# A change to a kernel

A Trainium2 kernel in Tile for eight cores. Each change is traced through the code before it is run; then its result is given, and at the end why.

## The inputs

From the reference program:

~~~python
D_MODEL = 1024
BATCH = 1
SEQ = 1024
DEPTH = 2
GRID_W = 64
CTX_LEN = 256
N_MIXERS = 2
MIXER_ATTN = 0
MIXER_POOL = 1
N_HEADS = 8
HEAD_DIM = 64
V_DIM = 2 * HEAD_DIM
QK_WIDTH = N_HEADS * 2 * HEAD_DIM
V_WIDTH = N_HEADS * V_DIM
ROPE_BASE = 10000.0
ROPE_PAIRS_PER_AXIS = HEAD_DIM // 4
POOL_WINDOWS = (2, 4, 8, 16)
N_POOL_GROUPS = len(POOL_WINDOWS)
POOL_GROUP = D_MODEL // N_POOL_GROUPS
D_FF = -(-8 * D_MODEL // (3 * 256)) * 256
Q_BLOCK = 128
ALPHA = (2.0 * DEPTH) ** 0.25
BETA = (8.0 * DEPTH) ** -0.25
LN_EPS = 1e-5
N_MOD = 6
N_ATTN_LAYERS = (DEPTH + 1) // 2
N_POOL_LAYERS = DEPTH // 2
kernel_name = "hybrid_diffattn_pool_dit_backbone"
_drawn_inputs = setup_float32
def setup_float32(seed: int = 0) -> dict:
    key = jax.random.key(0)
    ks = jax.random.split(key, 16)
    D = D_MODEL
    f32 = jnp.float32
    return {
        "x": jax.random.normal(ks[0], (BATCH, SEQ, D), f32),
        "c": jax.random.normal(ks[1], (BATCH, D), f32),
        "ctx": jax.random.normal(ks[2], (BATCH, CTX_LEN, D), f32),
        "c_ctx": jax.random.normal(ks[3], (D,), f32),
        "w_mod": jax.random.normal(ks[4], (DEPTH, D, N_MOD * D), f32) * (0.5 * D ** -0.5),
        "b_mod": jax.random.normal(ks[5], (DEPTH, N_MOD * D), f32) * 0.01,
        "ln_g": 1.0 + 0.02 * jax.random.normal(ks[6], (DEPTH, 2, D), f32),
        "ln_b": 0.02 * jax.random.normal(ks[7], (DEPTH, 2, D), f32),
        "attn_w_qkv": jax.random.normal(ks[8], (N_ATTN_LAYERS, D, QK_WIDTH + QK_WIDTH + V_WIDTH), f32) * D ** -0.5,
        "attn_lambda": 0.1 * jax.random.normal(ks[9], (N_ATTN_LAYERS, 4, HEAD_DIM), f32),
        "attn_subln_g": 1.0 + 0.02 * jax.random.normal(ks[10], (N_ATTN_LAYERS, V_DIM), f32),
        "attn_w_o": jax.random.normal(ks[11], (N_ATTN_LAYERS, V_WIDTH, D), f32) * (V_WIDTH ** -0.5 * BETA),
        "pool_w": jax.random.normal(ks[12], (N_POOL_LAYERS, N_POOL_GROUPS, POOL_GROUP, POOL_GROUP), f32) * (POOL_GROUP ** -0.5 * BETA),
        "pool_scale": 0.5 + 0.05 * jax.random.normal(ks[13], (N_POOL_LAYERS, D), f32),
        "ffn_w_in": jax.random.normal(ks[14], (DEPTH, D, 2 * D_FF), f32) * D ** -0.5,
        "ffn_w_out": jax.random.normal(ks[15], (DEPTH, D_FF, D), f32) * (D_FF ** -0.5 * BETA),
    }
def setup_float32(seed=0):
    import zlib
    import numpy as np
    out = dict(_drawn_inputs(seed))
    spreads = {}
    factors = {'ctx': 5.329, 'b_mod': 8.0, 'attn_lambda': 8.0, 'attn_subln_g': 33.722, 'pool_scale': 8.0}
    for name, (base, spread) in spreads.items():
        noise = np.random.default_rng([zlib.crc32(name.encode()), seed]).standard_normal(out[name].shape)
        drawn = base * np.exp(spread * noise) if base else spread * noise
        out[name] = __import__('jax').numpy.asarray(drawn.astype(out[name].dtype))
    for name, factor in factors.items():
        out[name] = (out[name] * factor).astype(out[name].dtype)
    return out
def setup_inputs():
    return {k: jnp.asarray(v).astype(jnp.bfloat16) for k, v in setup_float32(0).items()}
~~~

## The kernel

This version passes the check below. Parts that the changes do not touch are left out, as marked.

~~~python
import math
import ml_dtypes
import numpy as np
import concourse.bass as bass
from concourse import mybir
BF = mybir.dt.bfloat16
F32 = mybir.dt.float32
I32 = mybir.dt.int32
ACT = mybir.ActivationFunctionType
ALU = mybir.AluOpType
AX = mybir.AxisListType
GROUPS = [list(range(8))]
ALPHA = math.sqrt(2.0)
EPS = 1e-5
FSH = 352
FT = (0, 128, 224)
NT = (5, 3)
def input_shard_spec():
    ax = ("core_a", "core_b", "hbm")
    return {"w_mod": (None, ax, None), "c": (None, ax), "c_ctx": (ax,)}
def _bf(a):
    return np.ascontiguousarray(a).astype(ml_dtypes.bfloat16)
def _tables():
# ... lines 24 to 29 left out
    t["cos"] = _bf(np.tile(np.cos(ang), (4, 1)))
    t["sin"] = _bf(np.tile(np.sin(ang), (4, 1)))
    perm = np.zeros((128, 128))
# ... lines 33 to 57 left out
        cols = full[:, :, [r * 128 + q for q in d1rows]]
# ... lines 59 to 74 left out
def kernel(tc, ins, outs):
    nc = tc.nc
    T = {k: nc.inline_tensor(v, name="tbl_" + k) for k, v in _tables().items()}
    T = {k: v[:] for k, v in T.items()}
    ins = {k: v[:] for k, v in ins.items()}
    pid = nc.sync.partition_id()
    sy = nc.sync
    SYNC = mybir.DependencyInfo(mybir.DependencyClass.Sync, mybir.DependencyReason.DATA)
    chain = []
    def ld(out, in_):
        d = sy.dma_start(out=out, in_=in_)
        if len(chain) >= 4:
            tc.add_manual_dep(d.ins, chain[-4].ins.name, SYNC, reason="queue depth")
        chain.append(d)
    def lds(out, in_):
        sy.dma_start(out=out, in_=in_)
    def bcast(vec, n):
        return vec.unsqueeze(0).broadcast_to((128, n))
    with tc.sbuf_pool(name="cst", bufs=1) as P, tc.psum_pool(name="ps", bufs=1) as PS:
        def ps1(tag, shape, dt=F32, name="ps"):
            return PS.tile(shape, dt, name=name + tag, tag=tag, bufs=2)
        def ps2(shape, dt=F32, name="psz"):
            return PS.tile(shape, dt, name=name, tag="z", bufs=2)
        def zpair(name):
            return [ps2([128, 512], name=name) for _ in range(2)]
        win, wout = [], []
        def loadw(L, pool):
            wi = pool.tile([128, 2, 8, FSH], BF, name=f"win{L}")
# ... lines 103 to 106 left out
            w2 = pool.tile([128, 3, 1024], BF, name=f"wout{L}")
# ... lines 108 to 114 left out
        E = E_ctx.__enter__()
        wma = E.tile([128, 2048], BF, name="wma")
        cc2 = P.tile([128, 2], BF, name="cc2")
        nc.scalar.dma_start(out=cc2[:, 0:1], in_=ins["c"].rearrange("o d -> d o"))
        nc.scalar.dma_start(out=cc2[:, 1:2], in_=ins["c_ctx"].unsqueeze(1))
        ident = P.tile([128, 128], BF, name="ident")
        nc.scalar.dma_start(out=ident[:], in_=T["ident"][:, :])
        for i in range(2):
            ld(wma[:, i * 1024:(i + 1) * 1024], ins["w_mod"][0, :, i * 1024:(i + 1) * 1024])
        mhalf = P.tile([128, 1], F32, name="mhalf")
        nc.vector.memset(mhalf[:], -0.5)
        rows0 = E.tile([128, 128], BF, name="rows0")
        nc.vector.memset(rows0[:], 0.0)
        rows = E.tile([128, 128], BF, name="rows")
        nc.vector.memset(rows[:], 0.0)
        def ldrows(t, r0, n, src):
            lds(t[r0:r0 + n, :], src.rearrange("(a b) -> a b", b=128))
        ldrows(rows0, 0, 16, ins["b_mod"][0, 0:2048])
        wqkv = E.tile([128, 3, 8, 128], BF, name="wqkv")
        wq_src = ins["attn_w_qkv"][0].rearrange("(k p) c -> p k c", p=128)
        def ldqkv(i):
            for k in range(2):
                ld(wqkv[:, i, 4 * k:4 * k + 4, :], wq_src[:, 4 * k:4 * k + 4, bass.ds(pid * 128 + i * 1024, 128)])
        xs = E.tile([128, 8, 1024], BF, name="xs")
        xv = ins["x"].rearrange("o (j p) d -> p (o j) d", p=128)
        for q in range(8):
            ld(xs[:, q, :], xv[:, q, :])
        ldqkv(1)
        perm = E.tile([128, 128], BF, name="perm")
        lds(perm[:], T["perm"][:, :])
        ldqkv(0)
        cos = E.tile([128, 1024], BF, name="cos")
        ld(cos[:], T["cos"][:, :])
        sin = E.tile([128, 1024], BF, name="sin")
        ld(sin[:], T["sin"][:, :])
        ldqkv(2)
        cs = E.tile([128, 2, 1024], BF, name="cs")
        for q in range(2):
            ld(cs[:, q, :], ins["ctx"].rearrange("o (j p) d -> p (o j) d", p=128)[:, q, :])
        ldrows(rows, 16, 16, ins["b_mod"][0, 3072:5120])
        ldrows(rows, 32, 8, ins["b_mod"][1, 1024:2048])
        ldrows(rows, 40, 16, ins["b_mod"][1, 3072:5120])
        ldrows(rows, 56, 8, ins["ln_g"][0, 0])
        ldrows(rows, 64, 8, ins["ln_b"][0, 0])
        ldrows(rows, 72, 8, ins["ln_g"][0, 1])
        ldrows(rows, 80, 8, ins["ln_g"][1, 0])
        ldrows(rows, 88, 8, ins["ln_b"][1, 0])
        ldrows(rows, 96, 1, ins["attn_subln_g"][0])
        lamv = E.tile([128, 256], BF, name="lamv")
        lds(lamv[:], bcast(ins["attn_lambda"].flatten(), 256))
        gbias = E.tile([8, 512], BF, name="gbias")
        for i in range(4):
            o_ = 2048 + 3072 * (i % 2)
            lds(gbias[2 * i:2 * i + 2, :], ins["b_mod"][i // 2, o_:o_ + 1024].rearrange("(a b) -> a b", b=512))
        gsel = P.tile([64, 8, 128], BF, name="gsel")
        lds(gsel[:], T["gsel"].rearrange("p (j q) -> p j q", j=8))
        wmg = E.tile([128, 4, 1024], BF, name="wmg")
        for i in range(4):
            ld(wmg[:, i, :], ins["w_mod"][i // 2, :, 2048 + 3072 * (i % 2):3072 + 3072 * (i % 2)])
        wo = P.tile([128, 8, 1024], BF, name="wo")
        for h in range(4):
            ld(wo[:, h, :], ins["attn_w_o"][0].rearrange("(h e) d -> e h d", e=128)[:, h, :])
        wmb = E.tile([128, 5, 1024], BF, name="wmb")
# ... lines 178 to 182 left out
        xown = [P.tile([80, 1024], BF, name="xown0"), P.tile([48, 1024], BF, name="xown1")]
        ld(xown[0][:], ins["x"][0, bass.ds(pid * 128, 80), :])
        ld(xown[1][:], ins["x"][0, bass.ds(pid * 128 + 80, 48), :])
        loadw(0, P)
        def exchange(dst, src, **kw):
            with tc.collective(replica_groups=GROUPS, shared_outs=[dst], sems=1) as cc:
                (recv,) = cc.sems
                n = cc.remote_dma_broadcast_einops(dst, src, remote_sem=recv, **kw)
                cc.wait_inc(recv, n, acquire=[dst])
        scv = P.tile([128, 2], BF, name="scv")
        silu = nc.scalar.activation(scv[:], cc2[:], ACT.Silu)
        pm = ps1("S", [128, 32], name="pm")
        for j in range(16):
            nc.tensor.matmul(pm[:, 2 * j:2 * j + 2], wma[:, j * 128:(j + 1) * 128], scv[:], start=True, stop=True)
        mpart = E.tile([128, 32], F32, name="mpart")
        nc.vector.tensor_copy(mpart[:], pm[:])
        mall = E.tile([128, 8, 32], F32, name="mall")
        exchange(mall[:], mpart[:], repeat="R p c -> S p R c")
        pre = nc.scalar.preload_act_table_set("natural_log_exp_and_others")
        tc.add_manual_dep(pre.ins, silu.ins.name, mybir.DependencyInfo(mybir.DependencyClass.NoSync, mybir.DependencyReason.DATA), reason="table order")
        colp0 = ps1("S", [128, 128], BF, name="colp0")
        nc.tensor.transpose(colp0[:], rows0[:], ident[:])
        cols0 = P.tile([128, 16], F32, name="cols0")
        nc.vector.tensor_copy(cols0[:], colp0[:, 0:16])
        nc.vector.tensor_scalar(cols0[:, 8:16], cols0[:, 8:16], 1.0, None, op0=ALU.add)
        mod1 = P.tile([128, 16, 2], F32, name="mod1")
        nc.vector.tensor_reduce(out=mod1[:].rearrange("p a b -> p (a b)"), in_=mall[:].rearrange("p r c -> p c r"), axis=AX.X, op=ALU.add)
        nc.vector.tensor_tensor(mod1[:], mod1[:], cols0[:].unsqueeze(2).broadcast_to((128, 16, 2)), op=ALU.add)
        xT = E.tile([128, 8, 1024], BF, name="xT")
        cT = E.tile([128, 8, 256], BF, name="cT")
        bk = [ps2([128, 1024], BF, name="xz")[:] for _ in range(2)] + [ps1(tg, [128, 1024], BF, name="xb")[:] for tg in ("st", "st", "m", "m", "S", "S")]
        for j in range(8):
            for k in range(8):
                nc.tensor.transpose(bk[k][:, j * 128:(j + 1) * 128], xs[:, j, k * 128:(k + 1) * 128], ident[:])
        def modulate(o, i, k, v):
            if k % 2 == 0:
                nc.scalar.activation(o, i, ACT.Identity, bias=mod1[:, k, v:v + 1], scale=mod1[:, 8 + k, v:v + 1])
            else:
                nc.vector.tensor_scalar(o, i, mod1[:, 8 + k, v:v + 1], mod1[:, k, v:v + 1], op0=ALU.mult, op1=ALU.add)
        for k in range(8):
            modulate(xT[:, k, :].rearrange("p (t j a) -> p j t a", t=8, j=8), bk[k].rearrange("p (j t a) -> p j t a", j=8, t=8), k, 0)
        qA = P.tile([128, 1024], BF, name="qA")
        qB = P.tile([128, 1024], BF, name="qB")
        kA = P.tile([128, 1280], BF, name="kA")
        kB = P.tile([128, 1280], BF, name="kB")
# ... lines 228 to 231 left out
        vaug = P.tile([128, 10, 129], BF, name="vaug")
        nc.gpsimd.memset(vaug[:, :, 128:129], 1.0)
        def rope(i, halves, dstA, dstB):
            for k in range(8):
                for h in range(2):
                    nc.tensor.matmul(halves[h], wqkv[:, i, k, :], xT[:, k, h * 512:(h + 1) * 512], start=(k == 0), stop=(k == 7))
            raw = E.tile([128, 1024], BF, name="raw", tag="raw", bufs=2)
            t1 = E.tile([128, 1024], BF, name="t1", tag="t1", bufs=1)
            t2 = E.tile([128, 1024], BF, name="t2", tag="t2", bufs=1)
            for h in range(2):
                hs = slice(h * 512, (h + 1) * 512)
                nc.scalar.copy(raw[:, hs], halves[h])
            return raw, t1, t2, dstA, dstB
        def rope2(raw, t1, t2, dstA, dstB):
            for h in range(2):
                hs = slice(h * 512, (h + 1) * 512)
                pr = ps1("S", [128, 512], name="prps")
                nc.tensor.matmul(pr[:], perm[:], raw[:, hs], start=True, stop=True)
                nc.vector.tensor_tensor(t1[:, hs], raw[:, hs], cos[:, hs], op=ALU.mult)
                nc.vector.tensor_tensor(t2[:, hs], pr[:], sin[:, hs], op=ALU.mult)
                nc.vector.tensor_tensor(dstA[0:64, hs], t1[0:64, hs], t2[0:64, hs], op=ALU.add)
                nc.vector.tensor_tensor(dstB[64:128, hs], t1[64:128, hs], t2[64:128, hs], op=ALU.add)
        kz = zpair("kps")
        rk = rope(1, [kz[0][:], kz[1][:]], kA, kB)
        qz = [ps1("m", [128, 512], name="qps") for _ in range(2)]
        rq = rope(0, [qz[0][:], qz[1][:]], qA, qB)
        rope2(*rk)
        for kk in range(2):
            cb = ps1("st", [128, 4, 256], BF, name="cb")
            for k4 in range(4):
                for j in range(2):
                    nc.tensor.transpose(cb[:, k4, j * 128:(j + 1) * 128], cs[:, j, (kk * 4 + k4) * 128:(kk * 4 + k4 + 1) * 128], ident[:])
            for k4 in range(4):
                modulate(cT[:, kk * 4 + k4, :], cb[:, k4, :], kk * 4 + k4, 1)
        rope2(*rq)
        ps = ps1("m", [128, 256], name="kcps")
        for k in range(8):
            nc.tensor.matmul(ps[:], wqkv[:, 1, k, :], cT[:, k, :], start=(k == 0), stop=(k == 7))
        nc.scalar.copy(kA[0:64, 1024:1280], ps[0:64, :])
        nc.scalar.copy(kB[64:128, 1024:1280], ps[64:128, :])
        def vproj(t):
            ps = ps1("m", [128, 128], name="vps")
            for k in range(8):
                lhs = xT[:, k, t * 128:(t + 1) * 128] if t < 8 else cT[:, k, (t - 8) * 128:(t - 7) * 128]
                nc.tensor.matmul(ps[:], lhs, wqkv[:, 2, k, :], start=(k == 0), stop=(k == 7))
            nc.scalar.copy(vaug[:, t, 0:128], ps[:])
        gall = P.tile([64, 512], BF, name="gall")
        grow = P.tile([128, 4, 1024], BF, name="grow")
        def gates():
            scvz = E.tile([128, 8, 8], BF, name="scvz")
            nc.vector.memset(scvz[:], 0.0)
            nc.vector.tensor_copy(scvz[:].rearrange("p a b -> p (a b)")[:, 0:64:9], scv[:, 0:1].broadcast_to((128, 8)))
            pg = ps2([8, 512], name="pg")
            for j in range(8):
                nc.tensor.matmul(pg[:], scvz[:, j, :], wmg[:, j // 2, (j % 2) * 512:(j % 2 + 1) * 512], start=(j == 0), stop=(j == 7))
            gp = E.tile([8, 512], BF, name="gp")
            nc.vector.scalar_tensor_tensor(gp[:], gbias[:], 0.125, pg[:], op0=ALU.mult, op1=ALU.add)
            exchange(gall[:], gp[:], repeat="R p c -> S (R p) c")
        def gate_row(i):
            for h in range(2):
                pgb = ps2([128, 512], name="pgb")
                nc.tensor.matmul(pgb[:], gsel[:, 2 * i + h, :], gall[:], start=True, stop=True)
                nc.scalar.mul(grow[:, i, h * 512:(h + 1) * 512], pgb[:], 1.0 / ALPHA)
        def scale_wo():
            for h in (4, 5, 6, 7, 0, 1, 2, 3):
                if h >= 4:
                    for hh in range(2):
                        hs = slice(hh * 512, (hh + 1) * 512)
                        nc.gpsimd.tensor_tensor(wo[:, h, hs], wo[:, h, hs], grow[:, 0, hs], op=ALU.mult)
                else:
                    nc.vector.tensor_tensor(wo[:, h, :], wo[:, h, :], grow[:, 0, :], op=ALU.mult)
        lt = E.tile([128, 2, 64], F32, name="lt")
        lv = lamv[:].rearrange("p (a b e) -> p a b e", a=2, b=2)
        nc.vector.tensor_tensor(lt[:], lv[:, :, 0, :], lv[:, :, 1, :], op=ALU.mult)
        ls = P.tile([128, 2], F32, name="ls")
        nc.vector.tensor_reduce(out=ls[:], in_=lt[:], axis=AX.X, op=ALU.add)
        le = P.tile([128, 2], F32, name="le")
        nc.scalar.activation(le[:], ls[:], ACT.Exp)
        nlam = P.tile([128, 1], F32, name="nlam")
        nc.vector.tensor_tensor(nlam[:], le[:, 1:2], le[:, 0:1], op=ALU.subtract)
        nc.vector.tensor_scalar(nlam[:], nlam[:], -0.2, None, op0=ALU.add)
        mpart2 = P.tile([128, 40], F32, name="mpart2")
        mall2 = P.tile([128, 8, 40], F32, name="mall2")
        cols = P.tile([128, 128], F32, name="cols")
        subg = P.tile([128, 1], F32, name="subg")
        colp = ps1("m", [128, 128], BF, name="colp")
        nc.tensor.transpose(colp[:], rows[:], ident[:])
        nc.vector.tensor_copy(cols[:], colp[:])
        nc.vector.tensor_scalar(subg[:], cols[:, 96:97], 0.8, None, op0=ALU.mult)
        def mods():
            pm2 = ps2([128, 40], name="pm2")
            for j in range(40):
                nc.tensor.matmul(pm2[:, j:j + 1], wmb[:, j // 8, (j % 8) * 128:(j % 8 + 1) * 128], scv[:, 0:1], start=True, stop=True)
            nc.vector.tensor_copy(mpart2[:], pm2[:])
            exchange(mall2[:], mpart2[:], repeat="R p c -> S p R c")
        oT = [P.tile([128, 8, 16 * n], BF, name=f"oT{i}") for i, n in enumerate(NT)]
        oR = [P.tile([128, 8, 16 * n], BF, name=f"oR{i}") for i, n in enumerate(NT)]
        qs, ks = (qB, qA), (kB, kA)
        rsl = (slice(64, 128), slice(0, 64))
        row = (slice(0, 1), slice(64, 65))
        nms = []
        for t in range(3):
            nms.append(P.tile([128, 2, 64], BF, name=f"nm{t}"))
            nc.gpsimd.memset(nms[t][:], 0.0)
        epst = P.tile([128, 1], F32, name="epst")
        nc.vector.memset(epst[:], EPS)
        mxs, pts, avs, oos = {}, {}, {}, {}
        def score_slot(t, kk):
            qsl = slice(t * 128, (t + 1) * 128)
            if kk == 0:
                mxs[t] = P.tile([128, 2, 3], F32, name="mx", tag="mx", bufs=3)
            mx = mxs[t]
            if kk < 4:
                g, h = divmod(kk, 2)
                S = ps1("S", [128, 512], name="S")
                nc.tensor.matmul(S[:], qs[g][:, qsl], ks[g][:, h * 512:(h + 1) * 512], start=True, stop=True)
                nc.vector.tensor_reduce(out=mx[:, g, h:h + 1], in_=S[:], axis=AX.X, op=ALU.max)
            else:
                S = ps1("S", [128, 2, 256], name="S")
                for g in range(2):
                    nc.tensor.matmul(S[:, g, :], qs[g][:, qsl], ks[g][:, 1024:1280], start=True, stop=True)
                nc.vector.tensor_reduce(out=mx[:, :, 2], in_=S[:], axis=AX.X, op=ALU.max)
                nc.vector.tensor_reduce(out=nms[t % 3][:, :, 0:1], in_=mx[:], axis=AX.X, op=ALU.max, negate=True)
        def put_max(t):
            qsl = slice(t * 128, (t + 1) * 128)
            nmT = ps1("S", [128, 128], BF, name="nmT")
            nc.tensor.transpose(nmT[:], nms[t % 3][:].rearrange("p a b -> p (a b)"), ident[:])
            for g in range(2):
                nc.scalar.copy(qs[g][row[g], qsl], nmT[row[g], :])
        def prob_slot(t, kk):
            qsl = slice(t * 128, (t + 1) * 128)
            if kk == 0:
                pts[t] = P.tile([128, 20, 128], BF, name="pt", tag="pt", bufs=2)
            st = ps1("st", [128, 4, 128], name="st")
            for k4 in range(4):
                g, kt = divmod(kk * 4 + k4, 10)
                nc.tensor.matmul(st[:, k4, :], ks[g][:, kt * 128:(kt + 1) * 128], qs[g][:, qsl], start=True, stop=True)
            nc.scalar.activation(pts[t][:, 4 * kk:4 * kk + 4, :], st[:], ACT.Exp, scale=0.125)
        def mix_slot(t, kk):
            if kk == 0:
                avs[t] = ps1("m", [128, 512], name="av")
            av = avs[t][:, 0:258].rearrange("p (g e) -> p g e", g=2)
            for i in range(4 * kk, 4 * kk + 4):
                g, kt = divmod(i, 10)
                nc.tensor.matmul(av[:, g, :], pts[t][:, i, :], vaug[:, kt, :], start=(kt == 0), stop=(kt == 9))
        def finish_slot(t, kk):
            av = avs[t][:, 0:258].rearrange("p (g e) -> p g e", g=2)
            if kk == 0:
                rc = P.tile([128, 2], F32, name="rc", tag="rc", bufs=2)
                nc.vector.reciprocal(rc[:], av[:, :, 128])
                o1 = P.tile([128, 128], F32, name="o1", tag="o1", bufs=2)
                nc.vector.tensor_scalar(o1[:], av[:, 0, 0:128], rc[:, 0:1], nlam[:, 0:1], op0=ALU.mult, op1=ALU.mult)
                oos[t] = P.tile([128, 128], F32, name="oo", tag="oo", bufs=2)
                nc.vector.scalar_tensor_tensor(oos[t][:], av[:, 1, 0:128], rc[:, 1:2], o1[:], op0=ALU.mult, op1=ALU.add)
            elif kk == 1:
                sq = P.tile([128, 128], F32, name="sq", tag="sq", bufs=2)
                ss = P.tile([128, 1], F32, name="ss", tag="ss", bufs=2)
                nc.scalar.activation(sq[:], oos[t][:], ACT.Square, accum_out=ss[:])
                rs_ = P.tile([128, 1], F32, name="rs_", tag="rs_", bufs=2)
                nc.scalar.activation(rs_[:], ss[:], ACT.Ln, bias=epst[:, 0:1], scale=1.0 / 128)
                nc.scalar.activation(rs_[:], rs_[:], ACT.Exp, scale=-0.5)
                oos[t] = (oos[t], rs_)
            elif kk == 2:
                oo, rs_ = oos[t]
                on = P.tile([128, 128], BF, name="on", tag="on", bufs=2)
                nc.vector.tensor_scalar(on[:], oo[:], rs_[:, 0:1], None, op0=ALU.mult)
                oos[t] = on
            elif kk == 3:
                tp = avs[t][:, 384:448].bitcast(BF)
                nc.tensor.transpose(tp, oos[t][:], ident[:])
                ci, tt = (0, t) if t < 5 else (1, t - 5)
                nc.scalar.mul(oT[ci][:, :, tt * 16:(tt + 1) * 16], tp.rearrange("p (s a) -> p s a", s=8), subg[:, 0:1])
        def round_(t):
            for kk in range(5):
                if 0 <= t + 3 < 8:
                    score_slot(t + 3, kk)
                if 0 <= t - 1 < 8:
                    finish_slot(t - 1, kk)
                if 0 <= t + 1 < 8:
                    prob_slot(t + 1, kk)
                if kk == 2 and 0 <= t + 2 < 8:
                    put_max(t + 2)
                if 0 <= t < 8:
                    mix_slot(t, kk)
        def norm(z, n):
            st = P.tile([128, 2, 6], F32, name="bst", tag="bst", bufs=2)
            for h in range(2):
                nc.vector.bn_stats(st[0:n, h, :], z[h][0:n])
            mv = P.tile([128, 2], F32, name="mv", tag="mv", bufs=2)
            nc.vector.bn_aggr(mv[0:n], st[0:n].rearrange("p a b -> p (a b)"))
            rstd = P.tile([128, 1], F32, name="rstd", tag="rstd", bufs=2)
            vv = P.tile([128, 2], F32, name="vv", tag="vv", bufs=2)
            v, w = vv[0:n, 0:1], vv[0:n, 1:2]
            r = rstd[0:n]
            nc.vector.tensor_scalar(v, mv[0:n, 1:2], EPS / (ALPHA * ALPHA), 256.0, op0=ALU.add, op1=ALU.mult)
            nc.vector.tensor_scalar(r.bitcast(I32), v.bitcast(I32), -0.5, float(0x5F3759DF), op0=ALU.mult, op1=ALU.add)
            for c in (3.0, 12.0):
                nc.vector.scalar_tensor_tensor(w, r, v, r, op0=ALU.mult, op1=ALU.mult)
                nc.vector.scalar_tensor_tensor(r, w, -c, r, op0=ALU.add, op1=ALU.mult)
            nmr = P.tile([128, 1], F32, name="nmr", tag="nmr", bufs=2)
            nc.vector.scalar_tensor_tensor(nmr[0:n], mv[0:n, 0:1], -1.0, r, op0=ALU.mult, op1=ALU.mult)
            t = P.tile([128, 1024], BF, name="tn", tag="tn", bufs=3)
            nc.vector.tensor_scalar(t[0:n, 512:1024], z[1][0:n], mv[0:n, 0:1], r, op0=ALU.subtract, op1=ALU.mult)
            nc.scalar.activation(t[0:n, 0:512], z[0][0:n], ACT.Identity, bias=nmr[0:n, 0:1], scale=r)
            return t
        def affine(t, n, i, tag):
            x = P.tile([128, 1024], BF, name="x" + tag, tag="x" + tag, bufs=1)
            nc.vector.tensor_tensor(x[0:n], t[0:n], lnrow[0:n, 0, i, :], op=ALU.mult)
            nc.vector.tensor_tensor(x[0:n], x[0:n], lnrow[0:n, 1, i, :], op=ALU.add)
            return x
        def spread(L, ci, t, n):
            tp = [ps2([128, 4, n], BF, name="ftp") for _ in range(2)]
            for k in (0, 4, 1, 5, 2, 6, 3, 7):
                nc.tensor.transpose(tp[k // 4][:, k % 4, :], t[0:n, k * 128:(k + 1) * 128], ident[0:n, 0:n])
            hs = P.tile([128, 8, 80], BF, name="hs", tag="hs", bufs=2)
            hv = hs[:].rearrange("p k r -> p (k r)")[:, 0:8 * n]
            h3 = hv.rearrange("p (k r) -> p k r", k=8)
            for k in range(4):
                nc.scalar.activation(h3[:, k, :], tp[0][:, k, :], ACT.Identity, bias=Bc[L][:, k:k + 1], scale=Gc[L][:, k:k + 1])
                nc.vector.tensor_scalar(h3[:, 4 + k, :], tp[1][:, k, :], Gc[L][:, k + 4:k + 5], Bc[L][:, k + 4:k + 5], op0=ALU.mult, op1=ALU.add)
            h = Lt.tile([128, 8, 8, n], BF, name="hT", tag=f"hT{ci}", bufs=1)
            exchange(h[:].rearrange("p r k c -> p r (k c)"), hv, repeat="R p c -> S p R c")
            return h
        def ffn(L, ci, hT, nt, b0, b1, part):
            n = (b1 - b0) * 16
            hid = Lt.tile([128, 3, 4, 8, 16], BF, name="hid", tag="hid", bufs=2)
            for f, f0 in enumerate(FT):
# ... lines 459 to 462 left out
                sg = Lt.tile([128, 8, 64], BF, name="sg", tag="sg", bufs=2)
# ... lines 464 to 475 left out
        def new_part(ci, nt):
            return Lt.tile([128, nt, 1024], BF, name="part", tag=f"part{ci}", bufs=1)
        def scatter(ci, nt, part):
            rs = Lt.tile([128, nt, 1024], BF, name="rs", tag=f"rs{ci}", bufs=1)
            exchange(rs[:].rearrange("p b c -> p (b c)"), part[:].rearrange("p b c -> p (b c)"), rearrange="R (S a) c -> S (R a) c")
            return rs
        def gather_sum(rs, nt, resid):
            n = nt * 16
            z = zpair("zf")
            for h in range(2):
                hsl = slice(h * 512, (h + 1) * 512)
                for b in range(nt):
                    nc.tensor.matmul(z[h][0:n], rsum[:, b, 0:n], rs[:, b, hsl], start=(b == 0), stop=False)
                nc.tensor.matmul(z[h][0:n], ident[0:n, 0:n], resid[0:n, hsl], start=False, stop=True)
            return z
        def oproj(ci):
            n = NT[ci] * 16
            z = zpair("zo")
            for h in range(2):
                hsl = slice(h * 512, (h + 1) * 512)
                for hd in range(8):
                    nc.tensor.matmul(z[h][0:n], oR[ci][:, hd, :], wo[:, hd, hsl], start=(hd == 0), stop=False)
                nc.tensor.matmul(z[h][0:n], ident[0:n, 0:n], xown[ci][:, hsl], start=False, stop=True)
            return z
        Gc, Bc, Gps = [], [], []
        def columns():
            mod2 = P.tile([128, 40], F32, name="mod2")
            nc.vector.tensor_reduce(out=mod2[:], in_=mall2[:].rearrange("p r c -> p c r"), axis=AX.X, op=ALU.add)
            nc.vector.tensor_tensor(mod2[:], mod2[:], cols[:, 16:56], op=ALU.add)
            for L in range(2):
                sh = mod2[:, 0:8] if L == 0 else mod2[:, 24:32]
                sc = mod2[:, 8:16] if L == 0 else mod2[:, 32:40]
                g = cols[:, 56:64] if L == 0 else cols[:, 80:88]
                b = cols[:, 64:72] if L == 0 else cols[:, 88:96]
                G = P.tile([128, 8], F32, name=f"G{L}")
                B = P.tile([128, 8], F32, name=f"B{L}")
                nc.vector.scalar_tensor_tensor(G[:], sc, 1.0, g, op0=ALU.add, op1=ALU.mult)
                nc.vector.scalar_tensor_tensor(B[:], sc, 1.0, b, op0=ALU.add, op1=ALU.mult)
                nc.vector.tensor_tensor(B[:], B[:], sh, op=ALU.add)
                Gc.append(G)
                Bc.append(B)
            Gp = P.tile([128, 8], F32, name="Gp")
            nc.vector.scalar_tensor_tensor(Gp[:], mod2[:, 16:24], 1.0, cols[:, 72:80], op0=ALU.add, op1=ALU.mult)
            Gps.append(Gp)
        def pool_proj(terms, resid):
            pl = [ps2([128, 4, 64], name="pl") for _ in range(2)]
            for k in (0, 4, 1, 5, 2, 6, 3, 7):
                for i, (src, n, mat) in enumerate(terms):
                    nc.tensor.matmul(pl[k // 4][:, k % 4, :], src[0:n, k * 128:(k + 1) * 128], mat(k // 2), start=(i == 0), stop=(i == len(terms) - 1))
            plT = P.tile([128, 8, 64], BF, name="plT", tag="plT", bufs=1)
            for k in range(4):
                nc.scalar.mul(plT[:, k, :], pl[0][:, k, :], Gps[0][:, k:k + 1])
                nc.vector.tensor_scalar(plT[:, 4 + k, :], pl[1][:, k, :], Gps[0][:, k + 4:k + 5], None, op0=ALU.mult)
            z = zpair("zp")
            for g in range(4):
                gsl = slice(g * 256, (g + 1) * 256)
                zg = z[g // 2][0:64, (g % 2) * 256:(g % 2 + 1) * 256]
                for k in range(2):
                    nc.tensor.matmul(zg, plT[:, 2 * g + k, :], wpool[:, 2 * g + k, :], start=(k == 0), stop=False)
                for i, (lhs, src, n) in enumerate(resid):
                    nc.tensor.matmul(zg, lhs, src[0:n, gsl], start=False, stop=(i == len(resid) - 1))
            return z
        def final(rs, x, segs, tags):
            t4 = norm(gather_sum(rs, 4, x), 64)
            y = Lt.tile([64, 1024], BF, name="y", tag="y", bufs=1)
            for h in range(2):
                hsl = slice(h * 512, (h + 1) * 512)
                nc.vector.tensor_tensor(y[:, hsl], t4[0:64, hsl], lnrow[0:64, 0, 3, hsl], op=ALU.mult)
                nc.vector.tensor_tensor(y[:, hsl], y[:, hsl], lnrow[0:64, 1, 3, hsl], op=ALU.add)
                fin = Lt.tile([64, 8, 512], BF, name="fin", tag=tags[h], bufs=1)
                exchange(fin[:], y[:, hsl], repeat="R p c -> S p R c")
                ov = outs[0][0].rearrange("(r q) d -> q r d", r=8)
                for p0, p1, q0 in segs:
                    sy.dma_start(out=ov[q0:q0 + p1 - p0, :, hsl], in_=fin[p0:p1])
        for t in range(10):
            vproj(t)
        gates()
        mods()
        gate_row(0)
        scale_wo()
        columns()
        gate_row(1)
        order = {mybir.EngineType.PE, mybir.EngineType.Activation, mybir.EngineType.DVE}
        with tc.manual_schedule(engines=order):
            for t in range(-3, 6):
                round_(t)
        exchange(oR[0][:], oT[0][:], rearrange="R p S r -> S p R r")
        E_ctx.__exit__(None, None, None)
        L_ctx = tc.tile_pool(name="late", bufs=1, reuse_waits="tile")
        Lt = L_ctx.__enter__()
        lnrow = Lt.tile([128, 2, 4, 1024], BF, name="lnrow")
        for i, nm in enumerate(("ln_g", "ln_b")):
            for L in range(2):
                ld(lnrow[:, i, 2 * L:2 * L + 2, :], bcast(ins[nm][L].flatten(), 2048).rearrange("p (a b) -> p a b", a=2))
        rsum = Lt.tile([128, 5, 80], BF, name="rsum")
        ld(rsum[:], T["rsum"].rearrange("p (b s) -> p b s", b=5))
        with tc.manual_schedule(engines=order):
            round_(6)
            z = oproj(0)
            round_(7)
            t1a = norm(z, 80)
            round_(8)
            h0 = spread(0, 0, t1a, 80)
        exchange(oR[1][:], oT[1][:], rearrange="R p S r -> S p R r")
        x1 = [affine(t1a, 80, 0, "a")]
        p0 = new_part(0, 5)
# ... lines 582 to 588 left out
        pd0 = Lt.tile([80, 384], BF, name="pd0")
        ld(pd0[:], T["pd0"][:, :])
        pd1 = Lt.tile([128, 4, 256], BF, name="pd1")
        ld(pd1[:], T["pd1"][bass.ds(pid, 1), :, :].rearrange("o p (m s) -> p (o m) s", m=4))
        wpool = Lt.tile([128, 8, 256], BF, name="wpool")
        ld(wpool[:], ins["pool_w"][0].rearrange("g (k p) o -> p (g k) o", p=128))
        pscale = Lt.tile([128, 1024], BF, name="pscale", tag="y", bufs=1)
# ... lines 596 to 603 left out
        hA = Lt.tile([64, 1024], BF, name="hA")
# ... lines 605 to 613 left out
        hB = Lt.tile([64, 1024], BF, name="hB")
        exchange(hB[:], t2b[40:48, :], repeat="R p c -> S (R p) c")
        x2b = affine(t2b, 48, 1, "d")
        def m1(i, n):
            return lambda w: pd1[0:n, i, w * 64:(w + 1) * 64]
# ... lines 619 to 624 left out
        r0 = scatter(0, 4, q0)
# ... lines 626 to 633 left out
~~~

## The check

Each version is built for the chip and then run in the instruction-level simulator with its race detector on. The run must end, and the outputs must be finite and agree with the reference within bounds. A version can fail by a data race, a semaphore race, a deadlock, NaN or inf, wrong values, a read of memory that it has not written, or a refusal by the build. The simulator fills memory that was never written with NaN and refuses most reads of bytes that still belong to an earlier tile. Tile gives a tile its slot at its first write; tiles of one tag take their slots in the order in which the code first writes them, while other ready work may be reordered; a deadlock over slots is found when the kernel is built.

## Change 1, to the kernel above

~~~diff
--- before.py
+++ after.py
@@ -123,13 +123,11 @@
             ld(wma[:, i * 1024:(i + 1) * 1024], ins["w_mod"][0, :, i * 1024:(i + 1) * 1024])
         mhalf = P.tile([128, 1], F32, name="mhalf")
         nc.vector.memset(mhalf[:], -0.5)
-        rows0 = E.tile([128, 128], BF, name="rows0")
-        nc.vector.memset(rows0[:], 0.0)
-        rows = E.tile([128, 128], BF, name="rows")
-        nc.vector.memset(rows[:], 0.0)
-        def ldrows(t, r0, n, src):
-            lds(t[r0:r0 + n, :], src.rearrange("(a b) -> a b", b=128))
-        ldrows(rows0, 0, 16, ins["b_mod"][0, 0:2048])
+        rowsa = E.tile([128, 128], BF, name="rowsa")
+        nc.vector.memset(rowsa[:], 0.0)
+        rowsb = E.tile([128, 128], BF, name="rowsb")
+        nc.vector.memset(rowsb[:], 0.0)
+        lds(rowsa[0:96, :], ins["b_mod"].rearrange("l (a b) -> (l a) b", b=128))
         wqkv = E.tile([128, 3, 8, 128], BF, name="wqkv")
         wq_src = ins["attn_w_qkv"][0].rearrange("(k p) c -> p k c", p=128)
         def ldqkv(i):
@@ -147,19 +145,13 @@
         ld(cos[:], T["cos"][:, :])
         sin = E.tile([128, 1024], BF, name="sin")
         ld(sin[:], T["sin"][:, :])
-        ldqkv(2)
         cs = E.tile([128, 2, 1024], BF, name="cs")
         for q in range(2):
             ld(cs[:, q, :], ins["ctx"].rearrange("o (j p) d -> p (o j) d", p=128)[:, q, :])
-        ldrows(rows, 16, 16, ins["b_mod"][0, 3072:5120])
-        ldrows(rows, 32, 8, ins["b_mod"][1, 1024:2048])
-        ldrows(rows, 40, 16, ins["b_mod"][1, 3072:5120])
-        ldrows(rows, 56, 8, ins["ln_g"][0, 0])
-        ldrows(rows, 64, 8, ins["ln_b"][0, 0])
-        ldrows(rows, 72, 8, ins["ln_g"][0, 1])
-        ldrows(rows, 80, 8, ins["ln_g"][1, 0])
-        ldrows(rows, 88, 8, ins["ln_b"][1, 0])
-        ldrows(rows, 96, 1, ins["attn_subln_g"][0])
+        ldqkv(2)
+        lds(rowsb[0:32, :], ins["ln_g"].rearrange("l j (a b) -> (l j a) b", b=128))
+        lds(rowsb[32:64, :], ins["ln_b"].rearrange("l j (a b) -> (l j a) b", b=128))
+        lds(rowsb[64:65, :], ins["attn_subln_g"])
         lamv = E.tile([128, 256], BF, name="lamv")
         lds(lamv[:], bcast(ins["attn_lambda"].flatten(), 256))
         gbias = E.tile([8, 512], BF, name="gbias")
@@ -200,11 +192,13 @@
         exchange(mall[:], mpart[:], repeat="R p c -> S p R c")
         pre = nc.scalar.preload_act_table_set("natural_log_exp_and_others")
         tc.add_manual_dep(pre.ins, silu.ins.name, mybir.DependencyInfo(mybir.DependencyClass.NoSync, mybir.DependencyReason.DATA), reason="table order")
+        cola = P.tile([128, 96], F32, name="cola")
         colp0 = ps1("S", [128, 128], BF, name="colp0")
-        nc.tensor.transpose(colp0[:], rows0[:], ident[:])
+        nc.tensor.transpose(colp0[:], rowsa[:], ident[:])
+        nc.vector.tensor_copy(cola[:], colp0[:, 0:96])
         cols0 = P.tile([128, 16], F32, name="cols0")
-        nc.vector.tensor_copy(cols0[:], colp0[:, 0:16])
-        nc.vector.tensor_scalar(cols0[:, 8:16], cols0[:, 8:16], 1.0, None, op0=ALU.add)
+        nc.vector.tensor_copy(cols0[:, 0:8], cola[:, 0:8])
+        nc.vector.tensor_scalar(cols0[:, 8:16], cola[:, 8:16], 1.0, None, op0=ALU.add)
         mod1 = P.tile([128, 16, 2], F32, name="mod1")
         nc.vector.tensor_reduce(out=mod1[:].rearrange("p a b -> p (a b)"), in_=mall[:].rearrange("p r c -> p c r"), axis=AX.X, op=ALU.add)
         nc.vector.tensor_tensor(mod1[:], mod1[:], cols0[:].unsqueeze(2).broadcast_to((128, 16, 2)), op=ALU.add)
@@ -242,33 +236,29 @@
                 hs = slice(h * 512, (h + 1) * 512)
                 nc.scalar.copy(raw[:, hs], halves[h])
             return raw, t1, t2, dstA, dstB
-        def rope2(raw, t1, t2, dstA, dstB):
-            for h in range(2):
-                hs = slice(h * 512, (h + 1) * 512)
-                pr = ps1("S", [128, 512], name="prps")
-                nc.tensor.matmul(pr[:], perm[:], raw[:, hs], start=True, stop=True)
-                nc.vector.tensor_tensor(t1[:, hs], raw[:, hs], cos[:, hs], op=ALU.mult)
-                nc.vector.tensor_tensor(t2[:, hs], pr[:], sin[:, hs], op=ALU.mult)
-                nc.vector.tensor_tensor(dstA[0:64, hs], t1[0:64, hs], t2[0:64, hs], op=ALU.add)
-                nc.vector.tensor_tensor(dstB[64:128, hs], t1[64:128, hs], t2[64:128, hs], op=ALU.add)
-        kz = zpair("kps")
-        rk = rope(1, [kz[0][:], kz[1][:]], kA, kB)
-        qz = [ps1("m", [128, 512], name="qps") for _ in range(2)]
-        rq = rope(0, [qz[0][:], qz[1][:]], qA, qB)
-        rope2(*rk)
-        for kk in range(2):
+        def rope_half(r, h):
+            raw, t1, t2, dstA, dstB = r
+            hs = slice(h * 512, (h + 1) * 512)
+            pr = ps1("S", [128, 512], name="prps")
+            nc.tensor.matmul(pr[:], perm[:], raw[:, hs], start=True, stop=True)
+            nc.vector.tensor_tensor(t1[:, hs], raw[:, hs], cos[:, hs], op=ALU.mult)
+            nc.vector.tensor_tensor(t2[:, hs], pr[:], sin[:, hs], op=ALU.mult)
+            nc.vector.tensor_tensor(dstA[0:64, hs], t1[0:64, hs], t2[0:64, hs], op=ALU.add)
+            nc.vector.tensor_tensor(dstB[64:128, hs], t1[64:128, hs], t2[64:128, hs], op=ALU.add)
+        def ctx_half(kk):
             cb = ps1("st", [128, 4, 256], BF, name="cb")
             for k4 in range(4):
                 for j in range(2):
                     nc.tensor.transpose(cb[:, k4, j * 128:(j + 1) * 128], cs[:, j, (kk * 4 + k4) * 128:(kk * 4 + k4 + 1) * 128], ident[:])
             for k4 in range(4):
-                modulate(cT[:, kk * 4 + k4, :], cb[:, k4, :], kk * 4 + k4, 1)
-        rope2(*rq)
-        ps = ps1("m", [128, 256], name="kcps")
-        for k in range(8):
-            nc.tensor.matmul(ps[:], wqkv[:, 1, k, :], cT[:, k, :], start=(k == 0), stop=(k == 7))
-        nc.scalar.copy(kA[0:64, 1024:1280], ps[0:64, :])
-        nc.scalar.copy(kB[64:128, 1024:1280], ps[64:128, :])
+                k = kk * 4 + k4
+                nc.scalar.activation(cT[:, k, :], cb[:, k4, :], ACT.Identity, bias=mod1[:, k, 1:2], scale=mod1[:, 8 + k, 1:2])
+        def kctx():
+            ps = ps1("m", [128, 256], name="kcps")
+            for k in range(8):
+                nc.tensor.matmul(ps[:], wqkv[:, 1, k, :], cT[:, k, :], start=(k == 0), stop=(k == 7))
+            nc.scalar.copy(kA[0:64, 1024:1280], ps[0:64, :])
+            nc.scalar.copy(kB[64:128, 1024:1280], ps[64:128, :])
         def vproj(t):
             ps = ps1("m", [128, 128], name="vps")
             for k in range(8):
@@ -293,31 +283,30 @@
                 nc.tensor.matmul(pgb[:], gsel[:, 2 * i + h, :], gall[:], start=True, stop=True)
                 nc.scalar.mul(grow[:, i, h * 512:(h + 1) * 512], pgb[:], 1.0 / ALPHA)
         def scale_wo():
-            for h in (4, 5, 6, 7, 0, 1, 2, 3):
-                if h >= 4:
-                    for hh in range(2):
-                        hs = slice(hh * 512, (hh + 1) * 512)
-                        nc.gpsimd.tensor_tensor(wo[:, h, hs], wo[:, h, hs], grow[:, 0, hs], op=ALU.mult)
-                else:
-                    nc.vector.tensor_tensor(wo[:, h, :], wo[:, h, :], grow[:, 0, :], op=ALU.mult)
-        lt = E.tile([128, 2, 64], F32, name="lt")
-        lv = lamv[:].rearrange("p (a b e) -> p a b e", a=2, b=2)
-        nc.vector.tensor_tensor(lt[:], lv[:, :, 0, :], lv[:, :, 1, :], op=ALU.mult)
-        ls = P.tile([128, 2], F32, name="ls")
-        nc.vector.tensor_reduce(out=ls[:], in_=lt[:], axis=AX.X, op=ALU.add)
-        le = P.tile([128, 2], F32, name="le")
-        nc.scalar.activation(le[:], ls[:], ACT.Exp)
+            for h in range(8):
+                for hh in range(2):
+                    hs = slice(hh * 512, (hh + 1) * 512)
+                    nc.gpsimd.tensor_tensor(wo[:, h, hs], wo[:, h, hs], grow[:, 0, hs], op=ALU.mult)
         nlam = P.tile([128, 1], F32, name="nlam")
-        nc.vector.tensor_tensor(nlam[:], le[:, 1:2], le[:, 0:1], op=ALU.subtract)
-        nc.vector.tensor_scalar(nlam[:], nlam[:], -0.2, None, op0=ALU.add)
+        def lambdas():
+            lt = E.tile([128, 2, 64], F32, name="lt")
+            lv = lamv[:].rearrange("p (a b e) -> p a b e", a=2, b=2)
+            nc.vector.tensor_tensor(lt[:], lv[:, :, 0, :], lv[:, :, 1, :], op=ALU.mult)
+            ls = P.tile([128, 2], F32, name="ls")
+            nc.vector.tensor_reduce(out=ls[:], in_=lt[:], axis=AX.X, op=ALU.add)
+            le = P.tile([128, 2], F32, name="le")
+            nc.scalar.activation(le[:], ls[:], ACT.Exp)
+            nc.vector.tensor_tensor(nlam[:], le[:, 1:2], le[:, 0:1], op=ALU.subtract)
+            nc.vector.tensor_scalar(nlam[:], nlam[:], -0.2, None, op0=ALU.add)
         mpart2 = P.tile([128, 40], F32, name="mpart2")
         mall2 = P.tile([128, 8, 40], F32, name="mall2")
-        cols = P.tile([128, 128], F32, name="cols")
+        colb = P.tile([128, 72], F32, name="colb")
         subg = P.tile([128, 1], F32, name="subg")
-        colp = ps1("m", [128, 128], BF, name="colp")
-        nc.tensor.transpose(colp[:], rows[:], ident[:])
-        nc.vector.tensor_copy(cols[:], colp[:])
-        nc.vector.tensor_scalar(subg[:], cols[:, 96:97], 0.8, None, op0=ALU.mult)
+        def row_cols():
+            colp = ps1("m", [128, 128], BF, name="colp")
+            nc.tensor.transpose(colp[:], rowsb[:], ident[:])
+            nc.vector.tensor_copy(colb[:], colp[:, 0:72])
+            nc.vector.tensor_scalar(subg[:], colb[:, 64:65], 0.8, None, op0=ALU.mult)
         def mods():
             pm2 = ps2([128, 40], name="pm2")
             for j in range(40):
@@ -354,7 +343,7 @@
                 nc.vector.tensor_reduce(out=nms[t % 3][:, :, 0:1], in_=mx[:], axis=AX.X, op=ALU.max, negate=True)
         def put_max(t):
             qsl = slice(t * 128, (t + 1) * 128)
-            nmT = ps1("S", [128, 128], BF, name="nmT")
+            nmT = ps2([128, 128], BF, name="nmT")
             nc.tensor.transpose(nmT[:], nms[t % 3][:].rearrange("p a b -> p (a b)"), ident[:])
             for g in range(2):
                 nc.scalar.copy(qs[g][row[g], qsl], nmT[row[g], :])
@@ -377,42 +366,55 @@
         def finish_slot(t, kk):
             av = avs[t][:, 0:258].rearrange("p (g e) -> p g e", g=2)
             if kk == 0:
-                rc = P.tile([128, 2], F32, name="rc", tag="rc", bufs=2)
-                nc.vector.reciprocal(rc[:], av[:, :, 128])
+                rc = P.tile([128, 3], F32, name="rc", tag="rc", bufs=2)
+                nc.vector.reciprocal(rc[:, 0:2], av[:, :, 128])
+                oos[t] = rc
+            elif kk == 1:
+                rc = oos[t]
+                nc.vector.tensor_tensor(rc[:, 2:3], rc[:, 0:1], nlam[:, 0:1], op=ALU.mult)
                 o1 = P.tile([128, 128], F32, name="o1", tag="o1", bufs=2)
-                nc.vector.tensor_scalar(o1[:], av[:, 0, 0:128], rc[:, 0:1], nlam[:, 0:1], op0=ALU.mult, op1=ALU.mult)
-                oos[t] = P.tile([128, 128], F32, name="oo", tag="oo", bufs=2)
-                nc.vector.scalar_tensor_tensor(oos[t][:], av[:, 1, 0:128], rc[:, 1:2], o1[:], op0=ALU.mult, op1=ALU.add)
-            elif kk == 1:
+                nc.scalar.mul(o1[:], av[:, 0, 0:128], rc[:, 2:3])
+                oos[t] = rc, o1
+            elif kk == 2:
+                rc, o1 = oos[t]
+                oo = P.tile([128, 128], F32, name="oo", tag="oo", bufs=2)
+                nc.vector.scalar_tensor_tensor(oo[:], av[:, 1, 0:128], rc[:, 1:2], o1[:], op0=ALU.mult, op1=ALU.add)
                 sq = P.tile([128, 128], F32, name="sq", tag="sq", bufs=2)
                 ss = P.tile([128, 1], F32, name="ss", tag="ss", bufs=2)
-                nc.scalar.activation(sq[:], oos[t][:], ACT.Square, accum_out=ss[:])
+                nc.scalar.activation(sq[:], oo[:], ACT.Square, accum_out=ss[:])
+                oos[t] = oo, ss
+            elif kk == 3:
+                oo, ss = oos[t]
                 rs_ = P.tile([128, 1], F32, name="rs_", tag="rs_", bufs=2)
                 nc.scalar.activation(rs_[:], ss[:], ACT.Ln, bias=epst[:, 0:1], scale=1.0 / 128)
                 nc.scalar.activation(rs_[:], rs_[:], ACT.Exp, scale=-0.5)
-                oos[t] = (oos[t], rs_)
-            elif kk == 2:
+                oos[t] = oo, rs_
+            elif kk == 4:
                 oo, rs_ = oos[t]
                 on = P.tile([128, 128], BF, name="on", tag="on", bufs=2)
                 nc.vector.tensor_scalar(on[:], oo[:], rs_[:, 0:1], None, op0=ALU.mult)
                 oos[t] = on
-            elif kk == 3:
-                tp = avs[t][:, 384:448].bitcast(BF)
-                nc.tensor.transpose(tp, oos[t][:], ident[:])
+            elif kk == 5:
+                tp = ps2([128, 128], BF, name="tp") if t < 5 else ps1("S", [128, 128], BF, name="tp")
+                nc.tensor.transpose(tp[:], oos[t][:], ident[:])
                 ci, tt = (0, t) if t < 5 else (1, t - 5)
-                nc.scalar.mul(oT[ci][:, :, tt * 16:(tt + 1) * 16], tp.rearrange("p (s a) -> p s a", s=8), subg[:, 0:1])
-        def round_(t):
+                nc.scalar.mul(oT[ci][:, :, tt * 16:(tt + 1) * 16], tp[:].rearrange("p (s a) -> p s a", s=8), subg[:, 0:1])
+        def round_(t, extra={}):
             for kk in range(5):
                 if 0 <= t + 3 < 8:
                     score_slot(t + 3, kk)
+                if 0 <= t + 1 < 8:
+                    prob_slot(t + 1, kk)
+                if kk == 0 and 0 <= t - 2 < 7 and t != 6:
+                    finish_slot(t - 2, 5)
                 if 0 <= t - 1 < 8:
                     finish_slot(t - 1, kk)
-                if 0 <= t + 1 < 8:
-                    prob_slot(t + 1, kk)
-                if kk == 2 and 0 <= t + 2 < 8:
+                if kk == 1 and 0 <= t + 2 < 8:
                     put_max(t + 2)
                 if 0 <= t < 8:
                     mix_slot(t, kk)
+                if kk in extra:
+                    extra[kk]()
         def norm(z, n):
             st = P.tile([128, 2, 6], F32, name="bst", tag="bst", bufs=2)
             for h in range(2):
@@ -501,12 +503,13 @@
         def columns():
             mod2 = P.tile([128, 40], F32, name="mod2")
             nc.vector.tensor_reduce(out=mod2[:], in_=mall2[:].rearrange("p r c -> p c r"), axis=AX.X, op=ALU.add)
-            nc.vector.tensor_tensor(mod2[:], mod2[:], cols[:, 16:56], op=ALU.add)
+            for a, b, c in ((0, 16, 24), (16, 24, 56), (24, 40, 72)):
+                nc.vector.tensor_tensor(mod2[:, a:b], mod2[:, a:b], cola[:, c:c + b - a], op=ALU.add)
             for L in range(2):
                 sh = mod2[:, 0:8] if L == 0 else mod2[:, 24:32]
                 sc = mod2[:, 8:16] if L == 0 else mod2[:, 32:40]
-                g = cols[:, 56:64] if L == 0 else cols[:, 80:88]
-                b = cols[:, 64:72] if L == 0 else cols[:, 88:96]
+                g = colb[:, 16 * L:16 * L + 8]
+                b = colb[:, 32 + 16 * L:40 + 16 * L]
                 G = P.tile([128, 8], F32, name=f"G{L}")
                 B = P.tile([128, 8], F32, name=f"B{L}")
                 nc.vector.scalar_tensor_tensor(G[:], sc, 1.0, g, op0=ALU.add, op1=ALU.mult)
@@ -515,7 +518,7 @@
                 Gc.append(G)
                 Bc.append(B)
             Gp = P.tile([128, 8], F32, name="Gp")
-            nc.vector.scalar_tensor_tensor(Gp[:], mod2[:, 16:24], 1.0, cols[:, 72:80], op0=ALU.add, op1=ALU.mult)
+            nc.vector.scalar_tensor_tensor(Gp[:], mod2[:, 16:24], 1.0, colb[:, 8:16], op0=ALU.add, op1=ALU.mult)
             Gps.append(Gp)
         def pool_proj(terms, resid):
             pl = [ps2([128, 4, 64], name="pl") for _ in range(2)]
@@ -547,18 +550,33 @@
                 ov = outs[0][0].rearrange("(r q) d -> q r d", r=8)
                 for p0, p1, q0 in segs:
                     sy.dma_start(out=ov[q0:q0 + p1 - p0, :, hsl], in_=fin[p0:p1])
-        for t in range(10):
-            vproj(t)
-        gates()
-        mods()
-        gate_row(0)
-        scale_wo()
-        columns()
-        gate_row(1)
         order = {mybir.EngineType.PE, mybir.EngineType.Activation, mybir.EngineType.DVE}
         with tc.manual_schedule(engines=order):
-            for t in range(-3, 6):
-                round_(t)
+            kz = zpair("kps")
+            rk = rope(1, [kz[0][:], kz[1][:]], kA, kB)
+            qz = [ps1("m", [128, 512], name="qps") for _ in range(2)]
+            rq = rope(0, [qz[0][:], qz[1][:]], qA, qB)
+            rope_half(rk, 0)
+            rope_half(rk, 1)
+            ctx_half(0)
+            rope_half(rq, 0)
+            ctx_half(1)
+            kctx()
+            def both(*fs):
+                return lambda: [f() for f in fs]
+            def v(t):
+                return lambda: vproj(t)
+            round_(-3, {0: v(0), 1: v(1), 2: both(v(2), lambda: rope_half(rq, 1)), 3: both(row_cols, v(3))})
+            round_(-2, {0: lambdas, 1: v(4), 2: v(5), 3: v(6), 4: gates})
+            round_(-1, {0: v(7), 1: v(8), 2: v(9)})
+            round_(0, {2: mods, 4: lambda: gate_row(0)})
+            scale_wo()
+            round_(1)
+            round_(2, {2: columns})
+            round_(3, {4: lambda: gate_row(1)})
+            round_(4)
+            round_(5)
+            finish_slot(4, 5)
         exchange(oR[0][:], oT[0][:], rearrange="R p S r -> S p R r")
         E_ctx.__exit__(None, None, None)
         L_ctx = tc.tile_pool(name="late", bufs=1, reuse_waits="tile")
@@ -575,6 +593,7 @@
             round_(7)
             t1a = norm(z, 80)
             round_(8)
+            finish_slot(7, 5)
             h0 = spread(0, 0, t1a, 80)
         exchange(oR[1][:], oT[1][:], rearrange="R p S r -> S p R r")
         x1 = [affine(t1a, 80, 0, "a")]
~~~

### Trace

1. The hunks, in order.
- Row loads: `rows0`/`rows` become `rowsa`/`rowsb` in pool E, filled by four wide DMAs; `ldqkv(2)` moves behind `cs`.
- `cola` [128,96] is copied from `colp0` (PSUM tag S); `cols0` is rebuilt from it.
- `rope2` is split into `rope_half`; `ctx_half` and `kctx` become functions; context modulation goes wholly to ScalarE.
- `scale_wo` runs all 8 heads on GpSimd; `lambdas` and `row_cols` become functions; `cols` becomes `colb` [128,72].
- `nmT` moves from tag S to tag z.
- `finish_slot` becomes six stages; `rc` is [128,3]; `tp` takes its own tile, tag z for t<5 and tag S otherwise.
- `round_` runs prob before finish, moves `put_max` to kk 1, adds stage 5 of t-2 and extras.
- `columns` takes new indices.
- The projections, `gates`, `mods` and `columns` move inside the first `manual_schedule`; `finish_slot(4, 5)` and `finish_slot(7, 5)` are added.

2. Row shapes. `b_mod` is (2, 6144), so `"l (a b) -> (l a) b"` gives 2·48 = 96 rows of 128, matching `rowsa[0:96]`. `ln_g` is (2,2,1024), which gives 32 rows. `attn_subln_g` is (1,128), for row 64. Are rows unwritten when transposed? Both tiles are memset over all 128 partitions before the DMAs; Tile orders the overlapping writes.

3. Column indices. Layer 0 chunk c is column c and layer 1 chunk c is column 48+c. Old 16:32 was `b_mod[0,3072:5120]`, chunks 24 to 39: `(0, 16, 24)`. Old 32:40 was `b_mod[1,1024:2048]`: 48+8 = 56. Old 40:56 was layer 1 from chunk 24: 72. All three triples agree, and the last ends at 88, below 96.

4. For the norms, column 8·(2l+j) starts `ln_g[l,j]`. L=0 reads 0:8, L=1 reads 16:24, and `Gp` reads 8:16 = `ln_g[0,1]`. `ln_b` sits 32 later: 32:40 and 48:56. `subg` reads 64, the attention gain. The 65 to 71 tail of `colb` is transposed zeros. `cols0` keeps shift in 0:8 and 1+scale in 8:16.

5. Rope. `t1` and `t2` have one slot each. Does q's first write precede k's last read? The order is `rope_half(rk, 0)`, `rope_half(rk, 1)`, `ctx_half(0)`, `rope_half(rq, 0)`; k's tiles are finished before q's need the slots. `raw` has two slots. No cycle arises: ScalarE does raw k, raw q, cb0, cb1, then the kctx copies, and PE produces each in that order.

6. `rope_half(rq, 1)` runs in round -3 at kk 2 and writes query columns 512 to 1023. Does a score read them earlier? Round -3 scores tile 0, columns 0:128. Tile 4, column 512, is scored in round 1. Context keys 1024:1280 come from `kctx()`, before any round. Closed.

7. `vaug`: `v(0)` to `v(9)` are spread over rounds -3 to -1, 4+3+3 = 10 tiles, and the first `mix_slot(0, 0)` is in round 0. The ones column is memset earlier. Every `vaug` tile is written before its read.

8. Tag m, two slots. After qz come `kcps`, the vproj tiles and `colp`, each drained by its own copy straight after. Then `avs[t]` is first written in round t kk 0. Its last reader is `finish_slot(t, 2)` in round t+1, and `avs[t+2]` first needs the slot in round t+2. Two live tiles fit, and no vproj remains after round -1.

9. Tag z, two slots. The order is kz×2, nmT0 (round -2 kk 1), pg (round -2 kk 4), nmT1, nmT2, pm2 (round 0 kk 2), pgb×2 (round 0 kk 4), nmT3, then tp0 (round 2 kk 0), nmT4, and so on. Each is drained by an instruction issued directly after its writer. Could a drain sit behind a later waiter? pg's drain waits only on the `gbias` load; tp's drain on `subg`, written in round -3. Neither depends on a later tile.

10. The second block holds `z = oproj(0)` from after round 6 until `norm(z, 80)` after round 7, which occupies both z slots. Does anything ask for z meanwhile? `put_max(t+2)` ends in round 5 (tile 7). `finish_slot(5, 5)` in round 7 takes tag S because of `if t < 5`. Tile 4's tp is pulled ahead by `finish_slot(4, 5)`, and `t != 6` skips the repeat. Without those lines a cycle would stand; with them it closes.

11. Stage coverage. Rounds 2 to 5 emit stage 5 of tiles 0 to 3; tile 4 is explicit; round 7 emits 5, round 8 emits 6, tile 7 is explicit. All of `oT[0]` precedes `exchange(oR[0][:]...)`, and all of `oT[1]` precedes its exchange. S is otherwise idle there: scores stop after round 4.

12. `finish_slot` handoffs. Round 1, tile 0: kk 0 stores `rc`; kk 1 fills `rc[:, 2:3]` and ScalarE multiplies PSUM `av` by it; kk 2 adds group 1; kk 3 takes Ln and Exp; kk 4 writes `on`; round 2 kk 0 transposes it. `1/sum·nlam` is the same product as the old two-scalar form. `rc`, `o1`, `oo` and `on` have two slots, and each is last read before tile t+2 writes. The `av` bank is read by ScalarE and VectorE; the Trainium skill's PSUM page says any two engines in one bank and quadrant collide. The kk 2 VectorE read needs `o1`, so it follows the ScalarE read; PE is then writing `avs[t+1]`, another bank.

13. Maxima. `score_slot(t+2, 4)` ends in round t-1; `put_max(t+2)` runs in round t kk 1; `prob_slot(t+2)` starts in round t+1. `nms[(t+3)%3]` is rewritten in round t kk 4, after its reader `put_max(t)` in round t-2. The preload of the fixed q and k rows is in left-out lines, ahead of these.

14. Collectives in a fixed order. PE waits at `gate_row(0)` (round 0) on `gall`, sent from `gates` in round -2; VectorE waits in round 2 on `mall2`, sent from `mods` in round 0. Every core sends before its own wait and no sender needs a later local instruction. `spread` already holds an exchange inside the second manual block, so the form is exercised. `scale_wo` on GpSimd touches SBUF only, legal since it cannot reach PSUM, and waits on `grow`; `gate_row(0)` needs nothing from `mall2`. No cycle.

15. `nlam` is written in round -2 and first read in round 1. `Gc`, `Bc` and `Gps` are filled in round 2; `Gc` and `Bc` are first used by `spread`, `Gps` by `pool_proj`. SBUF grows by a few hundred bytes; the total cannot be formed. Left-out lines might still name `cols`, but none printed does.

16. No fault was found. The riskiest access is stage 5's `tp` against the z pair held by `oproj(0)`, closed by `if t < 5`, `t != 6` and `finish_slot(4, 5)`. The remaining doubt is a build-time slot cycle in the long ordered block. The forecast is a pass.

Verdict before the run: it passes the check (chance of passing: 83 in 100).

### Result

The version passed the check.

## Why change 1 passed

A near version deadlocked:

~~~text
concourse.bass_interp.DeadlockException: Deadlock detected!
Tile tp_1386 (needed by I-1387, InstMatmult from kernel.py::399) is waiting for a slot of tag 'z' of pool 'ps' (bufs=2); all of that tag's slots are held by zo_1366, zo_1367.
If the tiles on a line above must be live at the same time, raise bufs= for their tag or give some of them another tag.
Core 0, ins I-1388, InstActivation from kernel.py::401 deadlocked waiting for instruction I-1387, InstMatmult from kernel.py::399 to complete in instruction I-1388
Core 0, ins I-1392, InstMatmult from kernel.py::365 deadlocked waiting for instruction I-1387, InstMatmult from kernel.py::399 to start in instruction I-1392
[cut]
~~~

From that version to this one:

~~~diff
--- before.py
+++ after.py
@@ -396,5 +396,5 @@
                 oos[t] = on
             elif kk == 5:
-                tp = ps2([128, 128], BF, name="tp") if t < 6 else ps1("S", [128, 128], BF, name="tp")
+                tp = ps2([128, 128], BF, name="tp") if t < 5 else ps1("S", [128, 128], BF, name="tp")
                 nc.tensor.transpose(tp[:], oos[t][:], ident[:])
                 ci, tt = (0, t) if t < 5 else (1, t - 5)
@@ -406,5 +406,5 @@
                 if 0 <= t + 1 < 8:
                     prob_slot(t + 1, kk)
-                if kk == 0 and 0 <= t - 2 < 8 and t != 6:
+                if kk == 0 and 0 <= t - 2 < 7 and t != 6:
                     finish_slot(t - 2, 5)
                 if 0 <= t - 1 < 8:
~~~

The deciding code is tag z (`bufs=2`) in the second ordered block. `z = oproj(0)` fills both slots after `round_(6)`, and `norm(z, 80)` reads them only after `round_(7)`. `round_(7)` issues `finish_slot(5, 5)`. Its line `ps2([128, 128], BF, name="tp") if t < 5 else ps1("S", ...)` sends tile 5 to tag S, free since the last scores in round 4.

The near version wrote `if t < 6`, so tile 5's `tp` asked for z. The message says so: `tp_1386`, needed by I-1387, waits while `zo_1366` and `zo_1367` hold every slot.

I-1388, named as waiting on I-1387, is an activation at line 401, the `nc.scalar.mul` that drains `tp`: the hunk below starts at line 396 and puts it there. `manual_schedule` fixes ScalarE's order, so norm's `nc.scalar.activation(t[0:n, 0:512], z[0][0:n], ...)` stands behind it. VectorE blocks too: `finish_slot(6, 2)` needs `o1`, which ScalarE multiplies after I-1388, and norm's VectorE reads of z come later. So neither slot is released. I-1392 is PE work behind I-1387.

The rule is in the code and the message: a tile whose drain precedes the holders' readers in a fixed order cannot take the holders' tag while they fill all its slots. The other hunk is inert: `round_` stops at 8, so `t - 2` never reaches 7.

On a chip. No chip run of this version is shown, and a pass in the simulator leaves that open.

The trace in hindsight. The forecast was right. Step 10 decided it: it found the zo pair holding both z slots and named `if t < 5` as the way out.

Step 10 overreaches with "Without those lines a cycle would stand", and step 16 repeats the three-line list. Only `if t < 5` keeps the z cycle away. Without `t != 6` and `finish_slot(4, 5)`, tile 4's `tp` would take z in round 6, before `oproj(0)`; those lines instead put the last part of `oT[0]` ahead of its exchange (not run).

Recounted and sound: 2·48 = 96 rows, the 88 column end, 4+3+3 values tiles, scores ending in round 4. Step 15's "a few hundred bytes" is too high: per partition `cola` adds 384 bytes and `colb` saves 224 against `cols`, so with the wider `rc` the printed hunks add under 200. Step 13 leaned on left-out lines for the fixed rows, step 15 for `cols` and the space total. The pass settles both, and the slot-cycle doubt of step 16.

To carry over. When a PSUM tile moves to another tag inside a fixed-order block, list which tiles hold that tag's slots at its first write, and check that their last readers do not stand behind the new tile's own drain on any engine.
